# A change to a kernel

A Trainium2 kernel in raw Bass. Each change is traced through the code before it is run; then its result is given, and at the end why.

## The inputs

From the reference program:

~~~python
D_MODEL = 1024
BATCH = 1
SEQ = 1024
DEPTH = 1
DEC_BATCH = 8
DEC_SEQ = 4
PAST_LEN = 8192
PAGE_SIZE = 128
D_MIX = D_MODEL
D_POOL = D_MIX // 4
POOL_WINDOWS = (2, 4, 8, 16)
N_POOL_GROUPS = len(POOL_WINDOWS)
POOL_GW = D_POOL // N_POOL_GROUPS
POOL_BUF = max(POOL_WINDOWS) - 1
D_SSM = D_MIX - D_POOL
SSM_HEADDIM = 64
SSM_HEADS = D_SSM // SSM_HEADDIM
SSM_GROUPS = 2
SSM_HPG = SSM_HEADS // SSM_GROUPS
SSM_STATE = 128
CONV_W = 4
CONV_DIM = D_SSM + 2 * SSM_GROUPS * SSM_STATE
CHUNK = 128
D_IN = D_POOL + D_SSM + CONV_DIM + SSM_HEADS
N_MEM = 256
MEM_HEADS = 4
MEM_HD = D_MODEL // MEM_HEADS
D_FF = 2816
EPS = 1e-6
kernel_name = 'hybrid_pool_ssd_macaron_decode_step'
~~~

The reference program's inputs, by name, type and shape:

~~~text
x_prompt: float32 [1, 1024, 1024]
x_sample: float32 [8, 4, 1024]
mem_prompt: float32 [1, 256, 1024]
cache_mem_k: float32 [1, 8, 256, 4, 256]
cache_mem_v: float32 [1, 8, 256, 4, 256]
state_pool: float32 [1, 8, 15, 256]
state_conv: float32 [1, 8, 3, 1280]
state_ssm: float32 [1, 8, 12, 64, 128]
g_ffn1: float32 [1, 1024]
w1_gate: float32 [1, 1024, 2816]
w1_up: float32 [1, 1024, 2816]
w1_down: float32 [1, 2816, 1024]
g_mix: float32 [1, 1024]
w_in: float32 [1, 1024, 2316]
conv_w: float32 [1, 4, 1280]
conv_b: float32 [1, 1280]
dt_bias: float32 [1, 12]
a_log: float32 [1, 12]
d_skip: float32 [1, 12]
ssm_norm: float32 [1, 768]
w_pool: float32 [1, 4, 64, 64]
pool_scale: float32 [1, 256]
w_out: float32 [1, 1024, 1024]
g_mem: float32 [1, 1024]
w_mem_k: float32 [1, 1024, 1024]
w_mem_v: float32 [1, 1024, 1024]
g_xq: float32 [1, 1024]
w_xq: float32 [1, 1024, 1024]
w_xo: float32 [1, 1024, 1024]
g_ffn2: float32 [1, 1024]
w2_gate: float32 [1, 1024, 2816]
w2_up: float32 [1, 1024, 2816]
w2_down: float32 [1, 2816, 1024]
g_final: float32 [1024]
~~~

## The kernel

This version passes the check below. Parts that the changes do not touch are left out, as marked.

~~~python
from contextlib import ExitStack
import concourse.bass as bass
from concourse import mybir
F32 = mybir.dt.float32
F32R = mybir.dt.float32r
I32 = mybir.dt.int32
ALU = mybir.AluOpType
ACT = mybir.ActivationFunctionType
AX = mybir.AxisListType
P = 128
D = 1024
KT = D // P
SEQ = 1024
NB = 8
SL = 4
NS = NB * SL
T = SEQ + NS
TN = T // 3
# ... lines 19 to 21 left out
FT = DFF // P
CHUNKS = FT // 2
EPS = 1e-6
# ... lines 25 to 36 left out
G1, GMIX, GMEM, GXQ, GF2, GFIN, CW, CB, GSSM, PSC = 0, 8, 16, 24, 32, 40, 48, 88, 98, 104
NPAR = 106
U_K, U_V, U_F1, U_IN, U_OUT, U_XQ, U_XO, U_F2 = 0, 8, 16, 82, 100, 108, 116, 124
U_END = U_F2 + 3 * FT
# ... lines 41 to 43 left out
TURNS = ((0, 0), (1, 0), (0, 1), (1, 1), (0, 2), (1, 2))
def wait(eng, sem, value):
    if not (isinstance(value, int) and value <= 0):
        eng.wait_ge(sem, value)
def cols(n):
    return slice(n * TN, (n + 1) * TN)
def bc(ap, shape):
    return ap.to_broadcast(shape)
def build(nc, A, O):
    ctx = ExitStack()
    with ctx:
# ... lines 55 to 70 left out
        w_hi = sb("w_hi", "WH", 0, [P, 6, 1024], F32R)
        w_lo = sb("w_lo", "WL", 0, [P, 6, 1024], F32R)
        raws = [sb("w_raw0", "WR", 0, [P, 1024]), sb("w_raw1", "WR", 4096, [P, 1024]), sb("w_raw2", "RB", 0, [P, 1024])]
        rb = sb("rb", "RB", 0, [P, T])
# ... lines 75 to 77 left out
        sqs = sb("sqs", "MID", 11264, [P, T])
        diagg = sb("diagg", "MID", 15488, [P, KT, P])
        mid_hi = sb("mid_hi", "MID", 22528, [P, 2, T], F32R)
        mid_lo = sb("mid_lo", "MID", 30976, [P, 2, T], F32R)
        gate = sb("gate", "MID", 39424, [P, 2, TN])
        prod = sb("prod", "MID", 42240, [P, 2, TN])
# ... lines 84 to 96 left out
        ones = const("ones", [P, P])
# ... lines 98 to 100 left out
        nrm = const("nrm", [P, 4, 9])
# ... lines 102 to 199 left out
        bank = [ctx.enter_context(nc.psum_tensor(f"bank{i}", [P, 512], F32)) for i in range(8)]
# ... lines 201 to 205 left out
        w_hid, w_ready, kv_used = sem("w_hid"), sem("w_ready"), sem("kv_used")
# ... lines 207 to 213 left out
        n_hi, n_lo, n_sq, n_sum, n_st, n_ms, n_rs = (
            sem("n_hi"), sem("n_lo"), sem("n_sq"), sem("n_sum"), sem("n_st"), sem("n_ms"), sem("n_rs"))
        y_dg, y_sq, y_sum, y_st, y_ms, y_rs = (sem("y_dg"), sem("y_sq"), sem("y_sum"), sem("y_st"), sem("y_ms"), sem("y_rs"))
        f_g, f_u, f_gs, f_us, f_s, f_p, f_mh, f_ml, f_d, f_x = (
            sem("f_g"), sem("f_u"), sem("f_gs"), sem("f_us"), sem("f_s"), sem("f_p"),
            sem("f_mh"), sem("f_ml"), sem("f_d"), sem("f_x"))
# ... lines 220 to 222 left out
        p_ready, p_free, p_pool, p_pfree = sem("p_ready"), sem("p_free"), sem("p_pool"), sem("p_pfree")
# ... lines 224 to 271 left out
        def stat_bank(v, n):
            return bank[1] if v == 2 and n < 2 else bank[6]
# ... lines 274 to 280 stand in the diff
            return w % 3 if w < U_F1 else w % 2
        def ring_count(w):
            return 16 * (w // 3 + 1) if w < U_F1 else 16 * ((6, 5)[w % 2] + (w - U_F1) // 2 + 1)
        block = ctx.enter_context(nc.Block())
        def wait_used(eng, w, i):
            if isinstance(i, int):
# ... lines 287 to 292 left out
                if U_IN <= w < U_OUT:
                    eng.wait_ge(p_ready, 6 * ((w - U_IN) // 2 + 1))
                    return
                if U_OUT <= w < U_F2:
                    group, second = divmod((w - U_OUT) // 2, 2)
                    eng.wait_ge(p_ready, 54 + 12 * group + (12 if second else 10))
# ... lines 299 to 303 left out
            stage, it = (w - u0) // 2 % 3, (w - u0) // 6
            if stage < 2:
                eng.wait_ge(f_u, 66 * f + 6 * it + 5 + stage + 6 * i)
# ... lines 307 to 309 left out
        def _(eng):
            def unit(u, src, i=None):
                w = u if i is None else u + 6 * i
                wait(eng, w_ready, w - 2 if u < U_F1 else w - 1 + (isinstance(w, int) and w == U_F1))
                dst = raws[ring(u)][:, :].rearrange("p (a b) -> p a b", a=src.shape[1])
                eng.dma_start(dst, src).then_inc(w_dma[ring(u)], 16)
# ... lines 316 to 342 left out
            def ffn_units(u0, name, i):
                for j in range(6):
                    kind = ("gate", "up", "gate", "up", "down", "down")[j]
                    view = wv[f"{name}_{kind}"]
                    if j < 4:
                        first = (2 * i + j // 2) * P
# ... lines 349 to 362 left out
            for n in range(NT):
                eng.wait_ge(f_x, 24 * CHUNKS - 16 + 8 * n)
                eng.dma_start(x_spill[:, :, cols(n)], x[:, :, cols(n)]).then_inc(s_spill, 16)
# ... lines 366 to 412 left out
            for n in range(2):
                eng.wait_ge(n_st, 7 + n)
                eng.dma_start(x[:, 0:YT, cols(n)], x_spill[:, 0:YT, cols(n)]).then_inc(s_back[n], 16)
# ... lines 416 to 423 left out
            eng.dma_start(x[:, 0:YT, cols(2)], x_spill[:, 0:YT, cols(2)]).then_inc(s_back[2], 16)
            for k in range(4):
                unit(U_XQ + k, wv["w_xq"][:, :, k * P:(k + 1) * P])
            for n in range(NT):
                eng.wait_ge(f_x, 24 * CHUNKS + 12 + 4 * (n + 1))
                eng.dma_start(x_spill[:, :, cols(n)], x[:, :, cols(n)]).then_inc(s_spill, 16)
# ... lines 430 to 433 left out
            eng.wait_ge(n_sq, 12)
# ... lines 435 to 459 left out
            for n in range(NT):
                eng.dma_start(x[:, :, cols(n)], x_spill[:, :, cols(n)]).then_inc(s_back[n], 16)
# ... lines 462 to 481 left out
        def _(eng):
            def lo(w, slot, ring_):
                eng.wait_ge(w_hid, w + 1)
                eng.tensor_tensor(w_lo[:, slot, :], raws[ring_][:, :], w_hi[:, slot, :].bitcast(F32), ALU.subtract)\
                   .then_inc(w_ready, 1)
            def lo_pair(w):
                for d in range(2):
                    lo(w + d, (w + d) % 6, ring(w + d))
            eng.memset(ones[:, :], 1.0).then_inc(s_const, 1)
# ... lines 491 to 494 left out
            eng.affine_select(out=upper[:, :], in_=ones[:, :], compare_op=ALU.is_ge, fill=0.0, base=0,
                              pattern=[[1, P]], channel_multiplier=-1).then_inc(s_const, 1)
            eng.affine_select(out=below[:, :], in_=ones[:, :], compare_op=ALU.is_gt, fill=0.0, base=0,
# ... lines 498 to 528 stand in the diff
            eng.memset(wpool[:, :, :], 0.0).then_inc(s_wpz, 1)
            eng.iota(ramp_i[:, :], pattern=[[1, PBUF]], base=1, channel_multiplier=0).then_inc(s_wpz, 1)
# ... lines 531 to 538 stand in the diff
            c = [0]
            def link(ins):
                c[0] += 1
                ins.then_inc(pool_c, 1)
                eng.wait_ge(pool_c, c[0])
# ... lines 544 to 561 left out
            for q_ in range(STEPS):
# ... lines 563 to 582 left out
                                      hT[:, :].rearrange("p (h d) -> p h d", d=HD),
                                      bc(cd[:, ch, :].unsqueeze(2), [P, HEADS, HD]), ALU.mult).then_inc(hc_ready, 1)
# ... lines 585 to 595 stand in the diff
            for b in range(NB):
# ... lines 597 to 605 left out
            for b in range(NB):
# ... lines 607 to 610 left out
                for m in range(2):
# ... lines 612 to 624 stand in the diff
            def hi_unit(u0, j, i):
                w = u0 + j
                slot = w % 6
                if isinstance(i, int) and w + 6 * i >= U_END:
                    return
                wait_used(eng, w - 6, i)
                eng.wait_ge(w_dma[ring(w)], 48 * i + ring_count(w))
                eng.activation(w_hi[:, slot, :], raws[ring(w)][:, :], ACT.Copy).then_inc(w_hid, 1)
# ... lines 633 to 635 left out
            def link(ins):
                c[0] += 1
                ins.then_inc(act_c, 1)
                eng.wait_ge(act_c, c[0])
            def norm_sq(v, n, src, K=KT, dst=None):
                wait(eng, n_st, 3 * v + n)
                out = sq[:, :, :] if dst is None else dst[:, 0:K, cols(n)]
                eng.activation(out, src[:, 0:K, cols(n)], ACT.Square).then_inc(n_sq, 1)
# ... lines 644 to 647 left out
            for t in range(2):
                eng.activation(sq[:, 0:3, 0:TN].rearrange("p a b -> p (a b)")[:, 0:D], mem[:, t, :], ACT.Square,
                               accum_out=nrm[:, 3, t:t + 1]).then_inc(mem_a, 1)
# ... lines 651 to 687 left out
            def ffn_turn(f, i, t):
                stage, n = TURNS[t]
                gi = 66 * f + t + 6 * i
                eng.wait_ge(f_gs, gi + 1)
                eng.activation(gate[:, t % 2, :], gate[:, t % 2, :], ACT.Silu).then_inc(f_s, 1)
                eng.wait_ge(f_p, gi + 1)
# ... lines 694 to 703 stand in the diff
            def ffn_last_split(u0, f, v, base_, g):
                i = CHUNKS - 1
                def split(n):
                    for k in range(KT):
# ... lines 708 to 717 stand in the diff
                hi_unit(u0, 7, i)
                ffn_turn(f, i, 5)
                hi_unit(u0, 8, i)
                hi_unit(u0, 9, i)
                split(1)
# ... lines 723 to 732 stand in the diff
                    eng.activation(sq[:, :, :], x[:, :, cols(n)], ACT.Square).then_inc(y_sq, 1)
                ffn_turn(f, i, 4)
                ffn_turn(f, i, 5)
# ... lines 736 to 738 left out
                for k in range(KT):
                    eng.wait_ge(f_x, base_ - 8 + k + 1)
                    eng.activation(sq[:, k, :], x[:, k, cols(2)], ACT.Square).then_inc(y_sq, 1)
# ... lines 742 to 829 left out
            def split_norm(v, base_, g, last_pair):
                for n in range(NT):
                    eng.wait_ge(f_x, base_ + 4 * (n + 1))
# ... lines 833 to 839 stand in the diff
            eng.wait_ge(s_hout, 16)
            split_norm(3, F_X1 + 12, GXQ, U_XQ + 2)
            for group in range(2):
                hi_pair(U_XQ + 4 + 4 * group)
                hi_pair(U_XQ + 6 + 4 * group)
# ... lines 845 to 896 left out
        def _(eng):
            c = [0]
            def link(ins):
                c[0] += 1
                ins.then_inc(dve_c, 1)
                eng.wait_ge(dve_c, c[0])
                return ins
# ... lines 904 to 910 left out
            def norm_sum(v, n):
                w = 3 * v + n
                eng.wait_ge(n_sq, w + 1)
                if v == 2:
                    a = z[:, :, cols(n)]
                    link(eng.tensor_tensor(a[:, 0:3, :], a[:, 0:3, :], a[:, 3:6, :], ALU.add))
                    link(eng.tensor_tensor(a[:, 0, :], a[:, 0, :], a[:, 1, :], ALU.add))
                    eng.tensor_tensor(a[:, 0, :], a[:, 0, :], a[:, 2, :], ALU.add).then_inc(n_sum, 1)
                else:
# ... lines 920 to 925 stand in the diff
                scan = v == 2 and n < 2
                if scan:
                    eng.wait_ge(s_h0o, 16 * YT)
                elif v == 2:
                    eng.wait_ge(s_hout, 16)
                ms, s = (ntmp2 if scan else ntmp)[:, 0, :], (ntmp2 if scan else ntmp)[:, 1, :]
                eng.tensor_scalar(ms, stat_bank(v, n)[:, 0:TN], 1.0 / (D_SSM if v == 2 else D), EPS, ALU.mult, ALU.add)\
                   .then_inc(n_ms, 1)
                eng.wait_ge(n_ms, w + 1)
                newton(ms, rb[:, cols(n)], s)
                eng.sem_inc(n_rs, 1)
            def norm_lo(v, n, k, src, g, off=0):
                eng.wait_ge(n_hi, split_at(v, n, k))
                eng.scalar_tensor_tensor(out=h_lo[:, off + k, cols(n)], in0=src[:, k, cols(n)], scalar=par[:, g + k:g + k + 1],
                                         in1=h_hi[:, off + k, cols(n)].bitcast(F32), op0=ALU.mult, op1=ALU.subtract)\
                   .then_inc(n_lo, 1)
# ... lines 942 to 946 left out
            for t in range(2):
                eng.tensor_scalar(mem[:, t, :], mem[:, t, :], nrm[:, 1, t:t + 1], None, ALU.mult).then_inc(mem_d, 1)
# ... lines 949 to 977 left out
            norm_sum(0, 0)
            eng.wait_ge(w_ready, U_F1 - 1)
            norm_rs(0, 0)
            kv_evac(vtok, 1)
# ... lines 982 to 1056 stand in the diff
                    src, sc = (a_.rearrange("p (b t) -> p b t", t=SL)[:, :, cut:] for a_ in (src, sc))
                return eng.tensor_tensor(out, src, sc, ALU.mult)
            def evict_in(pair, n, mm):
# ... lines 1060 to 1092 left out
                else:
# ... lines 1094 to 1098 left out
                    evict(j, z[:, m - 12, cols(n)], n * TN, (n + 1) * TN).then_inc(z_raw, 1)
                    eng.wait_ge(z_raw, j - 36 + 1)
                    eng.sem_inc(p_free, 1)
            def evict_dt(c_):
                a, w_ = DT_TILES[c_]
                eng.wait_ge(dt_raw, c_ + 1)
# ... lines 1105 to 1123 stand in the diff
            eng.sem_inc(s_stc, 1)
            eng.wait_ge(s_wpz, 2)
# ... lines 1126 to 1165 left out
            for pair in range(1, 6):
                for mm in range(2):
                    conv(2 * pair - 2 + mm)
                    evict_in(pair, 0, mm)
                if pair == 5:
                    evict_dt(0)
                for mm in range(2):
# ... lines 1173 to 1178 stand in the diff
                    evict_in(pair, 2, mm)
                if pair == 5:
                    evict_dt(2)
            for i in range(2):
# ... lines 1183 to 1202 left out
                for half, wn in ((0, WINDOWS[2 * i]), (1, WINDOWS[2 * i + 1])):
                    r = slice(64 * half, 64 * half + 64)
                    s = (win_a, win_b)[half]
                    link(eng.tensor_tensor(s[r, PBUF:2 * PBUF], s[r, PBUF:2 * PBUF], ramp[r, i, :], ALU.mult))
                    link(eng.scalar_tensor_tensor(out=(u_, win_a)[i][r, PBUF:], in0=s[r, PBUF:], scalar=1.0 / wn,
                                                  in1=u_[r, PBUF:], op0=ALU.mult, op1=ALU.subtract))
# ... lines 1209 to 1220 stand in the diff
            link(eng.memset(raw[:, :, :], 0.0))
            np_ = 8 * HEADS
# ... lines 1223 to 1265 left out
            for q_ in range(STEPS):
# ... lines 1267 to 1323 left out
                if q_ == 0:
# ... lines 1325 to 1338 left out
                    for j in range(YT):
                        eng.wait_ge(s_h0s, j + 1)
                        for half in range(2):
                            eng.wait_ge(s_h0st, 2 * j + half + 1)
# ... lines 1343 to 1354 left out
            def add_pair(j, m, n):
                eng.wait_ge(p_pool, j + 1)
                if m == 0:
                    eng.wait_ge(s_back[n], 16)
                if m == YT:
                    eng.wait_ge(s_brow, 16)
                xc = x[:, m, cols(n)]
                eng.tensor_tensor(xc, xc, bank[4 + j % 2][:, 0:TN], ALU.add).then_inc(p_pfree, 1)
                eng.wait_ge(p_ready, 54 + j + 1)
                eng.wait_ge(f_x, 24 * CHUNKS + j)
                eng.tensor_tensor(wtmp[:, :], bank[(54 + j) % 4][:, 0:TN], rb[:, cols(n)], ALU.mult).then_inc(p_free, 1)
                eng.wait_ge(p_free, 54 + j + 1)
                eng.wait_ge(p_pfree, j + 1)
                eng.tensor_tensor(xc, xc, wtmp[:, :], ALU.add).then_inc(f_x, 1)
# ... lines 1369 to 1372 left out
            add_pair(2, 2, 0)
            norm_sum(2, 2)
            add_pair(3, 3, 0)
            norm_rs(2, 2)
# ... lines 1377 to 1395 stand in the diff
                if group == 1 and n == 0 and m == 4:
                    eng.wait_ge(n_rs, 12)
                eng.tensor_tensor(q[:, KT - 1 - m, cols(n)], bank[(78 + nq) % 4][:, 0:TN], rb[:, cols(n)], ALU.mult)\
# ... lines 1399 to 1412 stand in the diff
                eng.wait_ge(p_ready, 102 + j + 1)
                xc = x[:, m, cols(n)]
                eng.tensor_tensor(xc, xc, bank[(102 + j) % 4][:, 0:TN], ALU.add).then_inc(f_x, 1)
                eng.wait_ge(f_x, 24 * CHUNKS + 24 + j + 1)
                eng.sem_inc(p_free, 1)
# ... lines 1418 to 1434 left out
            def att_lo(i):
# ... lines 1436 to 1438 left out
                eng.tensor_tensor(h_lo[:, 2 * h:2 * h + 2, tk],
                                  bank[(2, 5)[i % 2]][:, 0:256].rearrange("p (j t) -> p j t", j=2),
                                  h_hi[:, 2 * h:2 * h + 2, tk].bitcast(F32), ALU.subtract).then_inc(a_ol, 1)
# ... lines 1442 to 1466 left out
                    att_lo(i - 1)
            att_lo(NHT - 1)
# ... lines 1469 to 1508 stand in the diff
                eng.tensor_scalar(yrow[t][0:M, 512:1024], bank[y_banks(t)[1]][0:M, :], nrm[0:M, 1, t:t + 1], None, ALU.mult)\
                   .then_inc(y_c[1], 1)
            def y_sums(n):
                eng.wait_ge(y_sq, n + 1)
                link(eng.tensor_tensor(sq[:, 0:4, :], sq[:, 0:4, :], sq[:, 4:8, :], ALU.add))
                link(eng.tensor_tensor(sq[:, 0:2, :], sq[:, 0:2, :], sq[:, 2:4, :], ALU.add))
                eng.tensor_tensor(sqs[:, cols(n)], sq[:, 0, :], sq[:, 1, :], ALU.add).then_inc(y_sum, 1)
# ... lines 1516 to 1537 stand in the diff
                ffn_add(1, last, 2, m)
                if m == 1:
                    eng.wait_ge(y_sq, 4)
                    eng.tensor_tensor(sqs[:, cols(2)], sq[:, 0, :], sq[:, 1, :], ALU.add).then_inc(y_sum, 1)
                elif m > 1:
                    eng.wait_ge(y_sq, 2 + m + 1)
                    eng.wait_ge(y_sum, 2 + m - 1)
                    eng.tensor_tensor(sqs[:, cols(2)], sqs[:, cols(2)], sq[:, m, :], ALU.add).then_inc(y_sum, 1)
# ... lines 1546 to 1551 left out
        def _(eng):
# ... lines 1553 to 1556 left out
            def norm_stat(v, n):
                w = 3 * v + n
                eng.wait_ge(n_sum, w + 1)
                wait(eng, n_ms, w)
                s_ = sq[:, 0, :] if v != 2 else z[:, 0, cols(n)]
                eng.matmul(stat_bank(v, n)[:, 0:TN], ones[:, :], s_, start=True, stop=True).then_inc(n_st, 1)
# ... lines 1563 to 1583 left out
            def mem_unit(w, k):
                eng.wait_ge(w_ready, w + 1)
# ... lines 1586 to 1617 left out
            def ffn_half(u0, f, i, t, what, v=None):
                stage, n = TURNS[t]
                gi = 66 * f + t + 6 * i
                slot = (u0 + 2 * stage + what) % 6
                wait(eng, (f_gs, f_us)[what], gi - 1)
                out = bank[2 * what + t % 2][:, 0:TN]
                for k in range(KT):
                    ks = slice(k * P, (k + 1) * P)
                    if v is not None and stage == 0 and what == 0:
                        eng.wait_ge(n_lo, split_at(v, n, k))
                    mm = three(out, w_hi[:, slot, ks], w_lo[:, slot, ks], h_hi[:, k, cols(n)], h_lo[:, k, cols(n)],
                               k == 0, k == KT - 1)
                mm.then_inc((f_g, f_u)[what], 1)
            def ffn_turn(u0, f, i, t, v=None):
                ffn_half(u0, f, i, t, 0, v)
                ffn_half(u0, f, i, t, 1, v)
            def ffn_down(u0, f, i, n, between=None):
# ... lines 1635 to 1642 stand in the diff
                        mm = three(out, w_hi[:, slot, ms], w_lo[:, slot, ms], mid_hi[:, fi, cols(n)],
                                   mid_lo[:, fi, cols(n)], fi == 0, fi == 1)
                    mm.then_inc(f_d, 1)
                    if between is not None:
                        between(m)
            FXB = (0, 24 * CHUNKS + 48)
            def ffn(u0, f, i):
                eng.wait_ge(w_ready, u0 + 2 + 6 * i)
                ffn_turn(u0, f, i, 0)
                eng.wait_ge(w_ready, u0 + 4 + 6 * i)
                for t in (1, 2, 3):
                    ffn_turn(u0, f, i, t)
                eng.wait_ge(w_ready, u0 + 6 + 6 * i)
                ffn_down(u0, f, i, 0)
                for t in (4, 5):
                    ffn_turn(u0, f, i, t)
                ffn_down(u0, f, i, 1)
                ffn_down(u0, f, i, 2)
            def ffn_first(u0, f, v):
# ... lines 1662 to 1678 stand in the diff
                ffn_down(u0, f, 0, 1)
                ffn_down(u0, f, 0, 2)
            def ffn_last_split(u0, f, v):
                i = CHUNKS - 1
                eng.wait_ge(w_ready, u0 + 2 + 6 * i)
                ffn_turn(u0, f, i, 0)
                eng.wait_ge(w_ready, u0 + 4 + 6 * i)
                for t in (1, 2, 3):
                    ffn_turn(u0, f, i, t)
                eng.wait_ge(w_ready, u0 + 6 + 6 * i)
                ffn_down(u0, f, i, 0)
                ffn_turn(u0, f, i, 4)
                ffn_half(u0, f, i, 5, 0)
                norm_stat(v, 0)
                ffn_half(u0, f, i, 5, 1)
                ffn_down(u0, f, i, 1)
                ffn_down(u0, f, i, 2)
# ... lines 1696 to 1700 left out
            def project(w, n, v=None):
# ... lines 1702 to 1715 left out
                first = 2 if U_OUT <= w < U_XQ else 0
                for k in range(first, KT):
                    ks = slice(k * P, (k + 1) * P)
                    if v is not None:
                        eng.wait_ge(n_lo, split_at(v, n, k - first))
# ... lines 1721 to 1741 left out
            for pair in range(9):
                w = U_IN + 2 * pair
                eng.wait_ge(w_ready, w + 2)
                if pair == 5:
                    eng.wait_ge(s_wdtr, 2)
                    for c_, (a, w_) in enumerate(DT_TILES):
                        for k in range(KT):
                            mm = three(bank[(4, 7, 6)[c_]][0:HEADS, 0:w_], wdt_hi[:, k, :], wdt_lo[:, k, :],
                                       h_hi[:, k, a:a + w_], h_lo[:, k, a:a + w_], k == 0, k == KT - 1)
                        mm.then_inc(dt_raw, 1)
# ... lines 1752 to 1759 stand in the diff
                        for t in range(a // P, (a + w_ + P - 1) // P):
# ... lines 1761 to 1850 left out
            for q_ in range(STEPS):
# ... lines 1852 to 1908 left out
                for b in range(NB):
# ... lines 1910 to 1913 left out
                    for j in range(YT):
                        c_ = NS * j + SL * b
# ... lines 1916 to 1919 left out
                for j in range(YT):
                    for half in range(2):
                        bk = bank[(2, 3, 5, 6)[2 * (j % 2) + half]]
                        wait(eng, s_h0n, 2 * j + half - 3)
# ... lines 1924 to 1929 left out
            def project_all(u0, first=None, last=None):
                for group in range(2):
                    for n in range(NT):
                        for four in range(4):
                            w = u0 + 4 * group + four
# ... lines 1935 to 1944 stand in the diff
            eng.wait_ge(s_kv2, 32)
# ... lines 1946 to 1953 left out
            def values(i):
# ... lines 1955 to 1957 left out
                for dt2 in range(2):
                    o = bank[(2, 5)[i % 2]][:, P * dt2:P * dt2 + P]
                    for m in range(2):
                        c_ = (2 * h + dt2) * P
# ... lines 1962 to 2030 left out
            def y_turn(t):
                M = P if t < 8 else NS
                if t == 0:
                    eng.wait_ge(y_dg, KT)
                    eng.wait_ge(f_gs, 132)
                if t == 1:
                    eng.wait_ge(f_us, 132)
                if t == 5:
                    eng.wait_ge(f_x, FXB[1] + 24 * CHUNKS)
# ... lines 2040 to 2046 left out
                                        diagg[:, 4 * h + k, :], start=True, stop=True)
                    mm.then_inc(y_t, 1)
# ... lines 2049 to 2055 stand in the diff
                if m - 1 in Y_MID:
                    y_turn(2 + Y_MID.index(m - 1))
            last = CHUNKS - 1
            eng.wait_ge(w_ready, U_F2 + 2 + 6 * last)
            ffn_turn(U_F2, 1, last, 0)
            eng.wait_ge(w_ready, U_F2 + 4 + 6 * last)
            for t in (1, 2, 3):
                ffn_turn(U_F2, 1, last, t)
            eng.wait_ge(w_ready, U_F2 + 6 + 6 * last)
# ... lines 2065 to 2105 left out
~~~

## The check

Each version is built for the chip and then run in the instruction-level simulator with its race detector on. The run must end, and the outputs must be finite and agree with the reference within bounds. A version can fail by a data race, a semaphore race, a deadlock, NaN or inf, wrong values, a read of memory that it has not written, or a refusal by the build. The simulator fills memory that was never written with NaN and refuses most reads of bytes that still belong to an earlier tile.

## Change 1, to the kernel above

~~~diff
--- before.py
+++ after.py
@@ -274,7 +274,9 @@
         def split_at(v, n, k):
             return (0, 24, 48, 66, 90)[v] + (6 if v == 2 else 8) * n + k + 1
         def y_banks(t):
-            return (2 * (t % 2), 2 * (t % 2) + 1) if t < 7 else ((4, 5), (6, 7))[t - 7]
+            return (2 * (t % 2), 2 * (t % 2) + 1) if t < 7 else ((4, 5), (7, 6))[t - 7]
+        def down_bank(dl):
+            return bank[(4, 5, 7)[dl % 3]]
         def y_group(t):
             return 1 if t < 5 else 2
         def ring(w):
@@ -498,31 +500,6 @@
                               pattern=[[-1, P]], channel_multiplier=1).then_inc(s_const, 1)
             for p in range(U_K // 2, U_F1 // 2 + 2):
                 lo_pair(2 * p)
-            def ffn_loop(u0, f):
-                def weights(j, i):
-                    for u in (u0 + j, u0 + j + 1):
-                        w = u + 6 * i
-                        if not (isinstance(w, int) and w >= U_END):
-                            lo(w, u % 6, ring(u))
-                def body(i):
-                    weights(4, i)
-                    for t, (stage, n) in enumerate(TURNS):
-                        gi = 66 * f + t + 6 * i
-                        eng.wait_ge(f_s, gi + 1)
-                        eng.wait_ge(f_us, gi + 1)
-                        eng.tensor_tensor(prod[:, t % 2, :], prod[:, t % 2, :], gate[:, t % 2, :], ALU.mult)\
-                           .then_inc(f_p, 1)
-                        eng.wait_ge(f_mh, gi + 1)
-                        eng.tensor_tensor(mid_lo[:, stage, cols(n)], prod[:, t % 2, :],
-                                          mid_hi[:, stage, cols(n)].bitcast(F32), ALU.subtract).then_inc(f_ml, 1)
-                        if t >= 4:
-                            weights(2 * t - 2, i)
-                return body
-            body = ffn_loop(U_F1, 0)
-            body(0)
-            with eng.Fori(1, CHUNKS - 1) as i:
-                body(i)
-            body(CHUNKS - 1)
             eng.wait_ge(s_spill, 48)
             eng.wait_ge(n_lo, split_at(1, 2, 7))
             eng.wait_ge(n_sq, 6)
@@ -531,8 +508,6 @@
             eng.wait_ge(s_wdtr, 1)
             eng.tensor_tensor(wdt_lo[:, :, :], wdt[:, :, :], wdt_hi[:, :, :].bitcast(F32), ALU.subtract)\
                .then_inc(s_wdtr, 1)
-            for p in range(9):
-                lo_pair(U_IN + 4 + 2 * p)
             eng.wait_ge(z_ready, 6 * NT)
             blk = up_s[:, 0:NS].rearrange("p (b t) -> p b t", t=SL)
             mem_b = up_s[:, NS:NS + NB]
@@ -585,11 +560,6 @@
                 if q_:
                     gate_y(q_ - 1)
             gate_y(STEPS - 1)
-            for p in range(3):
-                lo_pair(U_OUT + 4 + 2 * p)
-            lo_pair(U_XQ + 2)
-            for p in range(4):
-                lo_pair(U_XQ + 4 + 2 * p)
             eng.wait_ge(q_ready, 24)
             for i in range(2):
                 link(eng.memset(qm[i][:, :, :], 0.0))
@@ -612,13 +582,6 @@
                     link(eng.tensor_copy(by_head(pm[b % 2])[:, m, :, SL * b:SL * b + SL],
                                          by_head(pT_s)[:, m, :, SL * b:SL * b + SL]))
                 eng.sem_inc(b_p, 1)
-            for p in range(3):
-                lo_pair(U_XO + 4 + 2 * p)
-            lo_pair(U_F2 + 2)
-            body = ffn_loop(U_F2, 1)
-            with eng.Fori(0, CHUNKS - 1) as i:
-                body(i)
-            body(CHUNKS - 1)
         @block.scalar
         def _(eng):
             c = [0]
@@ -694,10 +657,11 @@
                 wait(eng, f_d, 264 * f + 24 * i - 24 + 8 * (n + 1))
                 eng.activation(mid_hi[:, stage, cols(n)], prod[:, t % 2, :], ACT.Copy).then_inc(f_mh, 1)
             def ffn(u0, f, i):
-                hi_unit(u0, 4, i)
-                hi_unit(u0, 5, i)
                 for t in range(6):
                     ffn_turn(f, i, t)
+                    if t == 0:
+                        hi_unit(u0, 4, i)
+                        hi_unit(u0, 5, i)
                     if t >= 4:
                         hi_unit(u0, 2 * t - 2, i)
                         hi_unit(u0, 2 * t - 1, i)
@@ -708,10 +672,11 @@
                         eng.wait_ge(f_x, base_ - 24 + 8 * n + k + 1)
                         norm_hi(n, k, x, g)
                     norm_sq(v, n, x)
-                hi_unit(u0, 4, i)
-                hi_unit(u0, 5, i)
                 for t in range(4):
                     ffn_turn(f, i, t)
+                    if t == 0:
+                        hi_unit(u0, 4, i)
+                        hi_unit(u0, 5, i)
                 split(0)
                 ffn_turn(f, i, 4)
                 hi_unit(u0, 6, i)
@@ -723,10 +688,11 @@
                 split(2)
             def ffn_last_rows(u0, f, base_):
                 i = CHUNKS - 1
-                hi_unit(u0, 4, i)
-                hi_unit(u0, 5, i)
                 for t in range(4):
                     ffn_turn(f, i, t)
+                    if t == 0:
+                        hi_unit(u0, 4, i)
+                        hi_unit(u0, 5, i)
                 for n in range(2):
                     eng.wait_ge(f_x, base_ - 24 + 8 * (n + 1))
                     wait(eng, y_sum, n)
@@ -833,7 +799,7 @@
                     for k in range(KT):
                         norm_hi(n, k, x, g)
                     norm_sq(v, n, x)
-                    if n == 0:
+                    if n == 1:
                         hi_pair(last_pair)
             for pair in range(3):
                 hi_pair(U_OUT + 4 + 2 * pair)
@@ -920,6 +886,16 @@
                     link(eng.tensor_tensor(sq[:, 0:4, :], sq[:, 0:4, :], sq[:, 4:8, :], ALU.add))
                     link(eng.tensor_tensor(sq[:, 0:2, :], sq[:, 0:2, :], sq[:, 2:4, :], ALU.add))
                     eng.tensor_tensor(sq[:, 0, :], sq[:, 0, :], sq[:, 1, :], ALU.add).then_inc(n_sum, 1)
+            def w_split(u, i=0):
+                w = u + 6 * i
+                if isinstance(w, int) and w >= U_END:
+                    return
+                eng.wait_ge(w_hid, w + 1)
+                eng.tensor_tensor(w_lo[:, u % 6, :], raws[ring(u)][:, :], w_hi[:, u % 6, :].bitcast(F32), ALU.subtract)\
+                   .then_inc(w_ready, 1)
+            def w_pair(w):
+                w_split(w)
+                w_split(w + 1)
             def norm_rs(v, n):
                 w = 3 * v + n
                 eng.wait_ge(n_st, w + 1)
@@ -982,75 +958,120 @@
             eng.wait_ge(s_ktout, 16)
             for k in range(KT):
                 norm_lo(0, 0, k, x, G1)
-            def ffn_product(f, i, t, half=None):
-                gi = 66 * f + t + 6 * i
-                n = TURNS[t][1]
-                if half != 1:
-                    eng.wait_ge(f_g, gi + 1)
-                    wait(eng, f_p, gi - 1)
-                    eng.tensor_tensor(gate[:, t % 2, :], bank[t % 2][:, 0:TN], rb[:, cols(n)], ALU.mult).then_inc(f_gs, 1)
-                if half == 0:
-                    return
+            def ffn_gate(f, i, t):
+                gi, n = 66 * f + t + 6 * i, TURNS[t][1]
+                eng.wait_ge(f_g, gi + 1)
+                wait(eng, f_p, gi - 1)
+                eng.tensor_tensor(gate[:, t % 2, :], bank[t % 2][:, 0:TN], rb[:, cols(n)], ALU.mult).then_inc(f_gs, 1)
+            def ffn_up(f, i, t):
+                gi, n = 66 * f + t + 6 * i, TURNS[t][1]
                 eng.wait_ge(f_u, gi + 1)
                 wait(eng, f_ml, gi - 1)
                 eng.tensor_tensor(prod[:, t % 2, :], bank[2 + t % 2][:, 0:TN], rb[:, cols(n)], ALU.mult).then_inc(f_us, 1)
+                eng.wait_ge(f_us, gi + 1)
+                eng.wait_ge(f_s, gi + 1)
+                eng.tensor_tensor(prod[:, t % 2, :], prod[:, t % 2, :], gate[:, t % 2, :], ALU.mult).then_inc(f_p, 1)
+            def ffn_mid(f, i, t):
+                stage, n = TURNS[t]
+                gi = 66 * f + t + 6 * i
+                eng.wait_ge(f_mh, gi + 1)
+                eng.tensor_tensor(mid_lo[:, stage, cols(n)], prod[:, t % 2, :],
+                                  mid_hi[:, stage, cols(n)].bitcast(F32), ALU.subtract).then_inc(f_ml, 1)
             def ffn_add(f, i, n, m):
                 dl = 8 * n + m
                 eng.wait_ge(f_d, 264 * f + dl + 24 * i + 1)
                 xc = x[:, m, cols(n)]
-                eng.scalar_tensor_tensor(out=xc, in0=bank[4 + dl % 2][:, 0:TN], scalar=0.5, in1=xc, op0=ALU.mult,
+                eng.scalar_tensor_tensor(out=xc, in0=down_bank(dl)[:, 0:TN], scalar=0.5, in1=xc, op0=ALU.mult,
                                          op1=ALU.add).then_inc(f_x, 1)
-            def ffn(f, i):
-                for t in range(4):
-                    ffn_product(f, i, t)
+            def ffn_head(u0, f, i):
+                w_split(u0 + 2, i)
+                w_split(u0 + 3, i)
+                ffn_gate(f, i, 0)
+                ffn_up(f, i, 0)
+                ffn_gate(f, i, 1)
+                ffn_mid(f, i, 0)
+                ffn_up(f, i, 1)
+                w_split(u0 + 4, i)
+                w_split(u0 + 5, i)
+                for t in (2, 3):
+                    ffn_gate(f, i, t)
+                    ffn_mid(f, i, t - 1)
+                    ffn_up(f, i, t)
+            def ffn_tail(u0, f, i):
                 for m in range(KT):
                     ffn_add(f, i, 0, m)
-                for t in (4, 5):
-                    ffn_product(f, i, t)
+                ffn_mid(f, i, 3)
+                ffn_gate(f, i, 4)
+                ffn_up(f, i, 4)
+                w_split(u0 + 6, i)
+                ffn_gate(f, i, 5)
+                ffn_mid(f, i, 4)
+                w_split(u0 + 7, i)
+                ffn_up(f, i, 5)
                 for n in (1, 2):
                     for m in range(KT):
                         ffn_add(f, i, n, m)
-            def ffn_last_split(f, v, g):
-                i = CHUNKS - 1
-                def add_split(n):
-                    for m in range(KT):
-                        ffn_add(f, i, n, m)
-                        if m:
-                            norm_lo(v, n, m - 1, x, g)
-                    norm_lo(v, n, KT - 1, x, g)
-                for t in range(4):
-                    ffn_product(f, i, t)
-                add_split(0)
-                norm_sum(v, 0)
-                ffn_product(f, i, 4)
-                ffn_product(f, i, 5, half=0)
-                norm_rs(v, 0)
-                ffn_product(f, i, 5, half=1)
-                add_split(1)
-                add_split(2)
+                        if n == 1 and m == 1:
+                            ffn_mid(f, i, 5)
+            def ffn(u0, f, i):
+                ffn_head(u0, f, i)
+                ffn_tail(u0, f, i)
             eng.wait_ge(kv_used, 16)
             for k in range(KT):
                 norm_lo(0, 1, k, x, G1)
             norm_sum(0, 1)
-            ffn_product(0, 0, 0)
+            ffn_gate(0, 0, 0)
+            ffn_up(0, 0, 0)
             norm_rs(0, 1)
-            ffn_product(0, 0, 1)
+            ffn_gate(0, 0, 1)
+            ffn_mid(0, 0, 0)
+            ffn_up(0, 0, 1)
             for k in range(KT):
                 norm_lo(0, 2, k, x, G1)
-            ffn_product(0, 0, 2)
+            eng.wait_ge(w_ready, U_F1 + 4)
+            w_split(U_F1 + 4)
+            w_split(U_F1 + 5)
+            ffn_gate(0, 0, 2)
+            ffn_mid(0, 0, 1)
+            ffn_up(0, 0, 2)
             norm_sum(0, 2)
+            ffn_gate(0, 0, 3)
+            ffn_mid(0, 0, 2)
             norm_rs(0, 2)
-            ffn_product(0, 0, 3)
+            ffn_up(0, 0, 3)
+            ffn_tail(U_F1, 0, 0)
+            with eng.Fori(1, CHUNKS - 1) as i:
+                ffn(U_F1, 0, i)
+            last = CHUNKS - 1
+            ffn_head(U_F1, 0, last)
             for m in range(KT):
-                ffn_add(0, 0, 0, m)
-            for t in (4, 5):
-                ffn_product(0, 0, t)
-            for n in (1, 2):
-                for m in range(KT):
-                    ffn_add(0, 0, n, m)
-            with eng.Fori(1, CHUNKS - 1) as i:
-                ffn(0, i)
-            ffn_last_split(0, 1, GMIX)
+                ffn_add(0, last, 0, m)
+                if m:
+                    norm_lo(1, 0, m - 1, x, GMIX)
+            norm_lo(1, 0, KT - 1, x, GMIX)
+            ffn_mid(0, last, 3)
+            ffn_gate(0, last, 4)
+            norm_sum(1, 0)
+            ffn_up(0, last, 4)
+            w_split(U_F1 + 6, last)
+            ffn_gate(0, last, 5)
+            ffn_mid(0, last, 4)
+            w_split(U_F1 + 7, last)
+            ffn_up(0, last, 5)
+            for m in range(KT):
+                ffn_add(0, last, 1, m)
+                if m == 1:
+                    ffn_mid(0, last, 5)
+            norm_rs(1, 0)
+            for m in range(KT):
+                ffn_add(0, last, 2, m)
+            for k in range(KT):
+                norm_lo(1, 1, k, x, GMIX)
+            for k in range(KT):
+                norm_lo(1, 2, k, x, GMIX)
+            norm_sum(1, 1)
+            w_split(U_F1 + 8, last)
+            w_split(U_F1 + 9, last)
             def evict(j, out, lo_, hi_, cut=None):
                 src, sc = bank[j % 4][:, lo_ - j // 2 % 3 * TN:hi_ - j // 2 % 3 * TN], rb[:, lo_:hi_]
                 if cut is not None:
@@ -1105,19 +1126,19 @@
                 wait(eng, dt_ready, c_ - 1)
                 eng.tensor_tensor(dtT[c_ % 2][0:HEADS, 0:w_], bank[(4, 7, 6)[c_]][0:HEADS, 0:w_], rb[0:HEADS, a:a + w_],
                                   ALU.mult).then_inc(dt_copied, 1)
-            norm_sum(1, 1)
-            norm_rs(1, 1)
             eng.wait_ge(s_spill, 48)
-            eng.wait_ge(n_sq, 6)
             for i in range(2):
                 link(eng.memset(pre[i][:, 0:3], 0.0))
             evict_in(0, 0, 0)
             evict_in(0, 0, 1)
+            norm_rs(1, 1)
+            evict_in(0, 1, 0)
+            evict_in(0, 1, 1)
             norm_sum(1, 2)
             norm_rs(1, 2)
-            for n in (1, 2):
-                for mm in range(2):
-                    evict_in(0, n, mm)
+            evict_in(0, 2, 0)
+            evict_in(0, 2, 1)
+            w_pair(U_IN + 4)
             eng.wait_ge(s_stT, 1)
             link(eng.tensor_copy(convT[:, :, :, :].rearrange("p m b t -> p (m b t)"), bank[5][:, 0:240]))
             link(eng.tensor_copy(poolT[:, :, :, :].rearrange("p m b t -> p (m b t)"), bank[5][:, 240:480]))
@@ -1173,6 +1194,7 @@
                     tail(2 * pair - 2 + mm)
                 for mm in range(2):
                     evict_in(pair, 1, mm)
+                w_pair(U_IN + 4 + 2 * pair)
                 if pair == 5:
                     evict_dt(1)
                 for mm in range(2):
@@ -1209,12 +1231,16 @@
                 eng.sem_inc(pmix, 1)
                 for mm in range(2):
                     evict_in(6, 2 * i, mm)
+                if i == 0:
+                    w_pair(U_IN + 16)
             for m in (10, 11):
                 tail(m)
             for pair in (7, 8):
                 for n in range(NT):
                     for mm in range(2):
                         evict_in(pair, n, mm)
+                    if n == 0:
+                        w_pair(U_IN + 4 + 2 * pair)
             eng.wait_ge(z_ready, 6 * NT)
             eng.wait_ge(dt_ready, NT)
             raw, ab, e_, r_, zz, qq, mx = ser
@@ -1377,19 +1403,27 @@
             for n in (1, 2):
                 for m in range(4):
                     add_pair(4 * n + m, m, n)
+                w_pair(U_OUT + 2 + 2 * n)
             for m in range(4):
                 add_pair(12 + m, 4 + m, 0)
-            for n in (1, 2):
-                add_pair(12 + 4 * n, 4, n)
-                for k in range(4):
-                    norm_lo(3, n - 1, k, x, GXQ)
-                add_pair(13 + 4 * n, 5, n)
-                for k in range(4, KT):
-                    norm_lo(3, n - 1, k, x, GXQ)
-                add_pair(14 + 4 * n, 6, n)
-                norm_sum(3, n - 1)
-                add_pair(15 + 4 * n, 7, n)
-                norm_rs(3, n - 1)
+            w_pair(U_XQ)
+            add_pair(16, 4, 1)
+            for k in range(4):
+                norm_lo(3, 0, k, x, GXQ)
+            add_pair(17, 5, 1)
+            for k in range(4, KT):
+                norm_lo(3, 0, k, x, GXQ)
+            add_pair(18, 6, 1)
+            add_pair(19, 7, 1)
+            norm_sum(3, 0)
+            add_pair(20, 4, 2)
+            for k in range(KT):
+                norm_lo(3, 1, k, x, GXQ)
+            add_pair(21, 5, 2)
+            norm_rs(3, 0)
+            add_pair(22, 6, 2)
+            add_pair(23, 7, 2)
+            w_pair(U_XQ + 2)
             def evict_q(nq):
                 group, n, m = nq // 12, nq % 12 // 4, 4 * (nq // 12) + nq % 4
                 eng.wait_ge(p_ready, 78 + nq + 1)
@@ -1399,14 +1433,22 @@
                    .then_inc(q_ready, 1)
                 eng.wait_ge(q_ready, nq + 1)
                 eng.sem_inc(p_free, 1)
+            norm_sum(3, 1)
             for k in range(KT):
                 norm_lo(3, 2, k, x, GXQ)
+            for nq in range(3):
+                evict_q(nq)
+            norm_rs(3, 1)
+            evict_q(3)
+            w_pair(U_XQ + 4)
             norm_sum(3, 2)
-            evict_q(0)
-            evict_q(1)
+            for nq in range(4, 7):
+                evict_q(nq)
             norm_rs(3, 2)
-            for nq in range(2, 24):
+            for nq in range(7, 24):
                 evict_q(nq)
+                if nq in (11, 13, 22):
+                    w_pair(U_XQ + 6 + 2 * (11, 13, 22).index(nq))
             def add_out(j, m, n):
                 if m == 0:
                     eng.wait_ge(s_back[n], 32)
@@ -1469,40 +1511,55 @@
             eng.wait_ge(a_oh, 33)
             eng.tensor_tensor(h_lo[:, :, SEQ:T], bank[7][:, 0:256].rearrange("p (j t) -> p j t", j=KT),
                               h_hi[:, :, SEQ:T].bitcast(F32), ALU.subtract).then_inc(a_ol, 1)
+            w_pair(U_XO + 4)
             for n in range(NT):
                 for m in range(4):
                     add_out(4 * n + m, m, n)
+            w_pair(U_XO + 6)
             for m in range(4):
                 add_out(12 + m, 4 + m, 0)
-            for n in (1, 2):
-                add_out(12 + 4 * n, 4, n)
-                for k in range(4):
-                    norm_lo(4, n - 1, k, x, GF2)
-                add_out(13 + 4 * n, 5, n)
-                for k in range(4, KT):
-                    norm_lo(4, n - 1, k, x, GF2)
-                add_out(14 + 4 * n, 6, n)
-                norm_sum(4, n - 1)
-                add_out(15 + 4 * n, 7, n)
-                norm_rs(4, n - 1)
+            w_pair(U_F2)
+            add_out(16, 4, 1)
+            for k in range(4):
+                norm_lo(4, 0, k, x, GF2)
+            add_out(17, 5, 1)
+            for k in range(4, KT):
+                norm_lo(4, 0, k, x, GF2)
+            add_out(18, 6, 1)
+            norm_sum(4, 0)
+            add_out(19, 7, 1)
+            add_out(20, 4, 2)
+            for k in range(KT):
+                norm_lo(4, 1, k, x, GF2)
+            add_out(21, 5, 2)
+            norm_rs(4, 0)
+            add_out(22, 6, 2)
+            add_out(23, 7, 2)
+            norm_sum(4, 1)
+            w_pair(U_F2 + 2)
             for k in range(KT):
                 norm_lo(4, 2, k, x, GF2)
+            ffn_gate(1, 0, 0)
+            norm_rs(4, 1)
+            ffn_up(1, 0, 0)
             norm_sum(4, 2)
-            ffn_product(1, 0, 0)
+            ffn_gate(1, 0, 1)
+            ffn_mid(1, 0, 0)
+            ffn_up(1, 0, 1)
+            w_split(U_F2 + 4)
+            w_split(U_F2 + 5)
+            ffn_gate(1, 0, 2)
+            ffn_mid(1, 0, 1)
+            ffn_up(1, 0, 2)
             norm_rs(4, 2)
-            for t in (1, 2, 3):
-                ffn_product(1, 0, t)
-            for m in range(KT):
-                ffn_add(1, 0, 0, m)
-            for t in (4, 5):
-                ffn_product(1, 0, t)
-            for n in (1, 2):
-                for m in range(KT):
-                    ffn_add(1, 0, n, m)
+            ffn_gate(1, 0, 3)
+            ffn_mid(1, 0, 2)
+            ffn_up(1, 0, 3)
+            ffn_tail(U_F2, 1, 0)
             for k in range(KT):
                 eng.tensor_scalar(diagg[:, k, :], ident[:, :], par[:, GFIN + k:GFIN + k + 1], None, ALU.mult).then_inc(y_dg, 1)
             with eng.Fori(1, CHUNKS - 1) as i:
-                ffn(1, i)
+                ffn(U_F2, 1, i)
             def y_out(t):
                 M = P if t < 8 else NS
                 eng.wait_ge(y_t, 2 * t + 2)
@@ -1516,22 +1573,26 @@
             def y_scale(group):
                 t = slice(0, 5) if group == 0 else slice(5, 9)
                 eng.wait_ge(y_st, group + 1)
-                link(eng.tensor_scalar(nrm[:, 0, t], bank[7][:, 16 * group:16 * group + t.stop - t.start], 1.0 / D, EPS, ALU.mult,
+                link(eng.tensor_scalar(nrm[:, 0, t], bank[6][:, 16 * group:16 * group + t.stop - t.start], 1.0 / D, EPS, ALU.mult,
                                        ALU.add))
                 eng.sem_inc(y_ms, 1)
                 newton(nrm[:, 0, t], nrm[:, 1, t], nrm[:, 2, t])
                 eng.sem_inc(y_rs, 1)
-            last = CHUNKS - 1
-            for t in range(4):
-                ffn_product(1, last, t)
+            ffn_head(U_F2, 1, last)
             for n in range(2):
                 for m in range(KT):
                     ffn_add(1, last, n, m)
+                    if n == 0 and m == 1:
+                        ffn_mid(1, last, 3)
             y_sums(0)
-            ffn_product(1, last, 4)
+            ffn_gate(1, last, 4)
+            ffn_up(1, last, 4)
             y_sums(1)
+            ffn_gate(1, last, 5)
+            ffn_mid(1, last, 4)
             y_scale(0)
-            ffn_product(1, last, 5)
+            ffn_up(1, last, 5)
+            ffn_mid(1, last, 5)
             y_out(0)
             y_out(1)
             for m in range(KT):
@@ -1635,8 +1696,8 @@
                 eng.wait_ge(f_ml, 66 * f + 2 * (n + 1) + 6 * i)
                 for m in range(KT):
                     dl = 8 * n + m
-                    wait(eng, f_x, FXB[f] + dl + 24 * i - 1)
-                    out = bank[4 + dl % 2][:, 0:TN]
+                    wait(eng, f_x, FXB[f] + dl + 24 * i - 2)
+                    out = down_bank(dl)[:, 0:TN]
                     ms = slice(m * P, (m + 1) * P)
                     for fi in range(2):
                         slot = (u0 + 4 + fi) % 6
@@ -1662,17 +1723,14 @@
                 eng.wait_ge(w_ready, u0 + 2)
                 wait(eng, f_x, FXB[f])
                 ffn_turn(u0, f, 0, 0, v)
-                if v == 0:
-                    norm_stat(0, 1)
+                norm_stat(v, 1)
                 eng.wait_ge(w_ready, u0 + 4)
                 ffn_turn(u0, f, 0, 1)
-                if v:
-                    norm_stat(v, 2)
-                for t in (2, 3):
-                    ffn_turn(u0, f, 0, t, v)
+                ffn_turn(u0, f, 0, 2, v)
+                ffn_half(u0, f, 0, 3, 0)
+                norm_stat(v, 2)
+                ffn_half(u0, f, 0, 3, 1)
                 eng.wait_ge(w_ready, u0 + 6)
-                if v == 0:
-                    norm_stat(v, 2)
                 ffn_down(u0, f, 0, 0)
                 for t in (4, 5):
                     ffn_turn(u0, f, 0, t, v)
@@ -1752,8 +1810,8 @@
                 for n in range(NT):
                     for mm in range(2):
                         project(w + mm, n, 1 if pair == 0 and mm == 0 else None)
-                    if pair == 0 and n < 2:
-                        norm_stat(1, n + 1)
+                        if pair == 0 and n == mm + 1:
+                            norm_stat(1, n)
                     if pair == 5:
                         eng.wait_ge(dt_copied, n + 1)
                         a, w_ = DT_TILES[n]
@@ -1935,10 +1993,12 @@
                             if n == 0 and four % 2 == 0:
                                 eng.wait_ge(w_ready, w + 2)
                             project(w, n, first if group == 0 and four == 0 else None)
-                            if group == 0 and n == 0 and (first, four) in ((2, 3), (3, 1)):
-                                norm_stat(first, 2)
-                        if last is not None and group == 1 and n > 0:
-                            norm_stat(last, n - 1)
+                            if group == 0 and n == 0 and (first, four) == (2, 3):
+                                norm_stat(2, 2)
+                            if group == 0 and n < 2 and (first, four) == (3, 2):
+                                norm_stat(3, n + 1)
+                            if last is not None and group == 1 and n == 2 and four == 0:
+                                norm_stat(last, 0)
             project_all(U_OUT, first=2, last=3)
             project_all(U_XQ, first=3)
             eng.wait_ge(q_ready, 24)
@@ -2049,7 +2109,7 @@
             def y_stat(group):
                 for c_, t in enumerate((range(5), range(5, 9))[group]):
                     M = P if t < 8 else NS
-                    mm = eng.matmul(bank[7][0:M, 16 * group + c_:16 * group + c_ + 1], sqs[:, t * P:t * P + M], ones[:, 0:1],
+                    mm = eng.matmul(bank[6][0:M, 16 * group + c_:16 * group + c_ + 1], sqs[:, t * P:t * P + M], ones[:, 0:1],
                                     start=True, stop=True)
                 mm.then_inc(y_st, 1)
             def y_between(m):
~~~

### Trace

1. Diff in order.
- `y_banks(8)` becomes (7, 6), and new `down_bank` cycles banks 4, 5, 7.
- GpSimd loses `ffn_loop` and every `lo_pair` from U_F1+4 on.
- ScalarE moves `hi_unit` 4 and 5 after turn 0, and `hi_pair(last_pair)` to n == 1.
- VectorE gains `w_split`/`w_pair` (w_lo, w_ready), and `ffn_gate`, `ffn_up`, `ffn_mid` (gate, prod, mid_lo; f_gs, f_us, f_p, f_ml). It reorders norms v=1, 3, 4 and drops `wait_ge(n_sq, 6)` before the `pre` memsets.
- The y statistic moves from bank 7 to bank 6.
- TensorE relaxes the down wait to -2 and moves several `norm_stat` calls.

2. Is each weight split exactly once, in order? GpSimd keeps `range(0, 10)` pairs, w = 0..19. VectorE waits `w_ready, U_F1 + 4` = 20 before w = 20, so two incrementers never overlap. The tail at i = 0 gives 22, 23; the head at i = 1 gives 24, 25, then 26, 27. The last chunk (60 added) gives 78, 79, 80, 81, then 82, 83, then 84, 85. `w_pair(U_IN + 4)` is 86, pairs 1..5 give 88..96, i == 0 gives 98, pairs 7 and 8 give 100, 102. OUT gives 104, 106, 108, then 110. XQ gives 112, then 114, 116, 118 at nq 11, 13, 22. XO gives 120, 122, 124, then 126. The sequence has no gap.

3. Can FFN turns deadlock? `ffn_up(0)` waits f_s 1; ScalarE's Silu needs only f_gs 1. f_p follows, then f_mh, then `ffn_mid(0)`. `ffn_up(t)` waits f_ml >= gi-1, met because mid(t-2) precedes it, including mid(5) of the previous chunk after add (1,1). Down n = 0, 1, 2 waits f_ml 2, 4, 6: mid 1 sits in the head, mid 3 after the n = 0 adds, mid 5 inside the n = 1 adds. Slot 6 reuse needs f_u 5, which TensorE reaches in turn 4 before `w_split(u0 + 6)`. These waits close.

4. Down banks: 24 per chunk is divisible by 3, so the cycle holds over chunks. For dl = 5 the wait is base + 3, meaning adds 0..2 are done, and bank 7 was last used by dl = 2. At the end, `y_turn(5)` waits f_x = FXB + 264, so bank 7 is free by turn 8. The y statistic and the second bank of turn 8 both moved from 7 to 6, so their old relation is kept. The lines with its wait are left out.

5. Statistics for v = 3. `norm_stat(3, 0)` follows project j = 20, and its n_sum is issued after add 19. `norm_rs(3, 0)` comes after add 21, so it finds n_st 10. `norm_stat(3, 1)` follows nq = 2 and is consumed after `evict_q(2)`. `norm_stat(3, 2)` follows nq = 6; projects 4..6 need evictions 0..2, already made, and `norm_sum(3, 2)` stands before `evict_q(4)`. No cycle.

6. v = 4. `norm_stat(4, 0)` follows j = 20 with n_sum after add 18. `norm_sq(4, 1)` then needs n_st 13, and `hi_pair(U_F2 + 2)` needs p_ready 124, j = 21, before VectorE asks after add 23. `norm_stat(4, 1)` follows turn 0, and `norm_rs(4, 1)` comes after gate 0. It closes.

7. Weight pairs against slot reuse: U_XQ+6 needs p_ready 88 (nq 9), asked at nq 11; U_XQ+8 needs 90, asked at 13; U_XQ+10 needs 100 (nq 21), asked at 22. U_OUT+6 needs 64 (j 9), asked after j 11. In the IN phase pair k asks for a slot freed by pair k-1. ScalarE's and the sync queue's full order there is left out, so these close only for TensorE.

8. v = 1 in the IN phase. TensorE now runs project (n0,mm0), (n0,mm1), (n1,mm0), `norm_stat(1, 1)`, (n1,mm1), (n2,mm0), (n2,mm1), `norm_stat(1, 2)`. VectorE evicts two, runs `norm_rs(1, 1)`, evicts two, then `norm_sum(1, 2)`. Project 5 needs bank 1, freed by evict 1. No deadlock.

9. What did the removed `eng.wait_ge(n_sq, 6)` guard? The sixth n_sq is ScalarE's `norm_sq(1, 2)`, which reads `x[:, 0:8, cols(2)]`. It waits n_st >= 5, hence `norm_stat(1, 1)`, which now follows project 2. The old VectorE waited `s_spill, 48` (the DMA readers of x) and n_sq 6 (the Square reader) straight before `memset(pre[i][:, 0:3])` and the evictions. GpSimd still keeps the pair, with n_lo added, before its own writes there. Spill plus Square are exactly the foreign readers of x, with the `norm_hi` reads covered by VectorE's own `norm_lo` waits.

10. Does another line order the Square before the writes? After the change VectorE runs `norm_sum(1, 1)` (n_sq 5), the two splits, s_spill, both memsets, evicts (0,0,*), `norm_rs(1, 1)` (n_st 5), and evicts (0,1,*). Only then does `norm_sum(1, 2)` wait n_sq 6. n_st 5 releases the Square but does not show it finished. s_spill only proves the adds and DMA reads. w_hid for U_IN+3 comes before `split(1)`. p_ready concerns h_hi and h_lo. Thus four evictions and two memsets are unordered with the Square.

11. The address of `pre` is left out. The retained spill wait points to storage released by x. If a buffer starts at an x row with a 3-column lead, the n = 1 eviction ends at byte 12 + 2816 = 2828 while cols(2) starts at 2816, so even a layout-aware argument about columns would overlap.

12. Weighing: counts, banks and FFN handshakes close. The exposed place is the Square of x cols(2) against the early `pre` writes, unordered on every schedule. It becomes a fault if `pre` lies in x, as the old waits indicate. Second is a possible cycle through the hidden ScalarE or sync order. The forecast is a data race, with doubt owing to the hidden placement.

Verdict before the run: it fails with a data race (chance of passing: 40 in 100).

### Result

The version failed with a data race.

~~~text
RaceCondition: Single-core race (core 0)
WRITE(pre0_84) without proper synchronization with prior op READ(x_49) which is Activation instruction #288, but this WRITE is only synchronized with Activation instructions through #287.
Prior Instruction I-1239 : ACT Activation wait:S[n_st]>=5 out=[dt.float32@sq_58_set:[[2816, 128], [1, 2816]]] in=[dt.float32@x_49_set+704:[[8448, 128], [1056, 8], [1, 352]], 0, 1, 0] func=ActivationFunctionType.Square  update:S[n_sq]++1
Current Instruction I-2949 : DVE TensorTensor wait:S[p_ready]>=3 out=[dt.float32@pre0_84_set+355:[[1083, 128], [1, 352]]] in=[dt.float32@bank2_set:[[512, 128], [1, 352]], dt.float32@rb_57_set+352:[[1056, 128], [1, 352]]] op=AluOpType.mult  update:S[p_free]++1
~~~

## Trying a fix

Steps 9 to 11 found this fault. Instruction #288 is `norm_sq(1, 2)`, reading `x` from 704. The write to `pre0` from 355 is `evict_in(0, 1, 0)`, ending at 707. The repair restores the `n_sq` 6 wait before both `pre` buffers are written.

~~~diff
--- before.py
+++ after.py
@@ -1128,4 +1128,5 @@
                                   ALU.mult).then_inc(dt_copied, 1)
             eng.wait_ge(s_spill, 48)
+            eng.wait_ge(n_sq, 6)
             for i in range(2):
                 link(eng.memset(pre[i][:, 0:3], 0.0))
~~~

The wait puts the last Square before both memsets and every eviction. It should not close a cycle: that Square needs `n_st` 5, TensorE reaches `norm_stat(1, 1)` after three projections into free banks, and `norm_sum(1, 1)` and `norm_rs(1, 0)` come earlier on VectorE. The new order of `evict_q` before `norm_sum(3, 2)` depends on where `q` lies, and the left-out ring waits could hide a second fault. These doubts are moderate. Chance of passing: 77 in 100.

The patched version passed the check.

The pass confirms that the wait removes the reported race without a deadlock or wrong values in the simulator; the patched version was not run on a chip. It cures the fault, but orders more than the reported pair needs: `norm_rs(1, 1)`, both memsets and the n = 0 evictions no longer overlap the Square. A place directly before `evict_in(0, 1, 0)` would still guard the named write. The rest of the change stays.

## Why change 1 failed

A wait on the event that releases a reader does not show that the read has finished; a writer on another engine has to wait, directly or through a chain of waits, on the read's completion or on an explicit drain behind it. The failing run's message agrees with that rule: this write is only synchronized with Activation instructions through #287. Before the change, the `n_sq` wait ahead of the memsets protected these lines.

The architecture overview of the Trainium skill calls unsynced access to the same memory a real hazard. A write that lands first would corrupt a sum of squares.

The trace in hindsight. The forecast was right, by the real cause. Steps 9 and 10 decided it. Step 11's conditional sum of the overlap agrees with the message, though it rested on the left-out placement of `pre`.

One step has false words. Step 3 says "Slot 6 reuse"; slots run 0 to 5, and weight `u0 + 6` is 22 for the first FFN, slot 22 % 6 = 4.

The patched version settles the doubt of steps 7 and 12 about a cycle through the hidden ScalarE or sync order: none appears in the simulator. Step 10 counts the memsets and the n = 0 evictions as unordered too, but the message names a later write, that of n = 1. The patched version orders all of them, so it does not tell which of them needed the wait.

To carry over. When a wait is removed ahead of writes into reused storage, list each engine that last read or wrote the storage and find another wait, direct or through a chain, or an explicit drain, that follows that access's completion; a wait on the event that merely releases the reader is not one.
